# A change to a kernel

A Trainium2 kernel in Tile. Each change is traced through the code before it is run; then its result is given, and at the end why.

## The inputs

From the reference program:

~~~python
D_MODEL = 1024
BATCH = 1
SEQ = 2048
DEPTH = 1
DEC_BATCH = 1
DEC_SEQ = 32
PAST_LEN = 128
CHUNK = 64
WINDOW = 128
WINDOW_CHUNKS = WINDOW // CHUNK
N_HEADS = 8
N_KV_HEADS = 2
HEAD_DIM = 64
GROUP = N_HEADS // N_KV_HEADS
ATTN_DIM = N_HEADS * HEAD_DIM
KV_DIM = N_KV_HEADS * HEAD_DIM
CONV_DIM = 512
CONV_WIDTH = 3
PLE_DIM = 256
ROPE_THETA = 10000.0
EPS = 1e-6
NEG = -1e30
SPLIT_SIZES = (ATTN_DIM, KV_DIM, KV_DIM, ATTN_DIM, CONV_DIM, CONV_DIM, CONV_DIM, CONV_DIM, D_MODEL, D_MODEL)
IN_DIM = 2 * ATTN_DIM + 2 * KV_DIM + 4 * CONV_DIM + 2 * D_MODEL
kernel_name = "hybrid_swa_sink_shortconv_stream_step"
_drawn_inputs = setup_inputs
def setup_inputs(seed: int = 0) -> dict:
    key = jax.random.key(seed)
    ks = jax.random.split(key, 20)
    f32 = jnp.float32
    L = min(WINDOW, PAST_LEN)
    nrm = lambda k_, shape, s: jax.random.normal(k_, shape, f32) * s
    return {
        "x_prompt": nrm(ks[0], (BATCH, SEQ, D_MODEL), 1.0),
        "x_sample": nrm(ks[1], (DEC_BATCH, DEC_SEQ, D_MODEL), 1.0),
        "p_prompt": nrm(ks[2], (DEPTH, BATCH, SEQ, PLE_DIM), 1.0),
        "p_sample": nrm(ks[3], (DEPTH, DEC_BATCH, DEC_SEQ, PLE_DIM), 1.0),
        "cache_k": nrm(ks[4], (DEPTH, DEC_BATCH, L, N_KV_HEADS, HEAD_DIM), 1.0),
        "cache_v": nrm(ks[5], (DEPTH, DEC_BATCH, L, N_KV_HEADS, HEAD_DIM), 1.0),
        "state_conv": nrm(ks[6], (DEPTH, DEC_BATCH, CONV_WIDTH - 1, CONV_DIM), 1.0),
        "ln_g": 1.0 + nrm(ks[7], (DEPTH, D_MODEL), 0.05),
        "w_in": nrm(ks[8], (DEPTH, D_MODEL, IN_DIM), D_MODEL ** -0.5),
        "q_norm_g": 1.0 + nrm(ks[9], (DEPTH, HEAD_DIM), 0.05),
        "k_norm_g": 1.0 + nrm(ks[10], (DEPTH, HEAD_DIM), 0.05),
        "sink": nrm(ks[11], (DEPTH, N_HEADS), 0.5),
        "conv_w": nrm(ks[12], (DEPTH, CONV_WIDTH, CONV_DIM), CONV_WIDTH ** -0.5),
        "w_attn_out": nrm(ks[13], (DEPTH, ATTN_DIM, D_MODEL), ATTN_DIM ** -0.5),
        "w_conv_out": nrm(ks[14], (DEPTH, CONV_DIM, D_MODEL), CONV_DIM ** -0.5),
        "w_o": nrm(ks[15], (DEPTH, D_MODEL, D_MODEL), D_MODEL ** -0.5),
        "w_ple_gate": nrm(ks[16], (DEPTH, D_MODEL, D_MODEL), D_MODEL ** -0.5),
        "w_ple_proj": nrm(ks[17], (DEPTH, PLE_DIM, D_MODEL), PLE_DIM ** -0.5),
    }
def setup_inputs(seed=0):
    import zlib
    import numpy as np
    out = dict(_drawn_inputs(seed))
    spreads = {}
    factors = {'q_norm_g': 8.0, 'sink': 64.0}
    for name, (base, spread) in spreads.items():
        noise = np.random.default_rng([zlib.crc32(name.encode()), seed]).standard_normal(out[name].shape)
        drawn = base * np.exp(spread * noise) if base else spread * noise
        out[name] = __import__('jax').numpy.asarray(drawn.astype(out[name].dtype))
    for name, factor in factors.items():
        out[name] = (out[name] * factor).astype(out[name].dtype)
    return out
~~~

## The kernel

This version passes the check below. Parts that the changes do not touch are left out, as marked.

~~~python
from contextlib import ExitStack
import concourse.bass as bass
import concourse.tile as tile
from concourse import mybir
from concourse._compat import with_exitstack
F32 = mybir.dt.float32
F32R = mybir.dt.float32r
AF = mybir.ActivationFunctionType
ALU = mybir.AluOpType
AX = mybir.AxisListType
P = 128
D = 1024
TP = 2048
TS = 32
TT = TP + TS
KT = 8
HALVES = [(0, 512), (1024, 528)]
QM = 528
# ... lines 19 to 22 left out
NV = 8
NC = 2 * P + 34
WB = 5
WARM = 5
AHEAD = 2
KP = 41
# ... lines 29 to 32 left out
UQ, UGA, UC, UM, UY, UO, UPG, UPP = 0, 6, 10, 26, 42, 50, 58, 66
@with_exitstack
def tile_hybrid_stream_step(ctx: ExitStack, tc: tile.TileContext, x, xT, pT, wu, consts, rope, ckT, cv_dup,
                            ck_raw, cv_raw, yT, kpo, vpo, cpo, kso, vso, cso):
    nc = tc.nc
    add, sub, mul = ALU.add, ALU.subtract, ALU.mult
    const = ctx.enter_context(tc.tile_pool(name="const", bufs=1))
    wp = ctx.enter_context(tc.tile_pool(name="wp", bufs=WB))
    tp = ctx.enter_context(tc.tile_pool(name="tp", bufs=15))
    dram = ctx.enter_context(tc.tile_pool(name="dram", bufs=1, space=bass.MemoryType.DRAM))
    psp = ctx.enter_context(tc.tile_pool(name="psp", bufs=8, space=bass.MemoryType.PSUM))
# ... lines 44 to 46 left out
        return psp.tile([P, 512], F32, tag="ps", name=name)
    def tmp(name, dt=F32, cols=W):
        return tp.tile([P, cols], dt, tag="t", name=name)
    def scratch(name, cols=TT):
        return dram.tile([P, cols], F32, tag=name, name=name)
# ... lines 52 to 56 left out
    sinks_sb = cst[:, 2 * P + 12:2 * P + 14]
# ... lines 58 to 61 left out
    ones = ctile([P, 1], "ones")
    nc.gpsimd.memset(ones, 1.0)
    halo = ctile([P, 4, 2], "halo")
    nc.gpsimd.memset(halo, 0.0)
    halo_out = ctile([P, 4, 2], "halo_out")
# ... lines 67 to 73 stand in the diff
    def size(ap):
        n = 1
        for d in ap.shape[1:]:
            n *= d
        return n
    def cost(key, op, kw):
        if op == "dma_start":
            return 0.9 if kw.get("accum_op") is not None else 0.57 if key == "G" else 0.42
        n = size(kw["out"])
        if key == "T":
            return max(0.109, 0.00044 * n + 0.0064)
        if key == "S":
            return 0.2 + 0.00082 * n + (0.13 if kw.get("accum_out") is not None else 0.0)
        if key == "G":
            return 2.03 if kw.get("op") == ALU.pow else 0.35 + 0.0021 * n
# ... lines 89 to 112 left out
    eV, eS, eG, eT, eY = [Engine(*x) for x in (("V", nc.vector), ("S", nc.scalar), ("G", nc.gpsimd), ("T", nc.tensor),
# ... lines 114 to 117 left out
    def free(tag, n=1):
        live[tag] -= n
        assert live[tag] >= 0, tag
# ... lines 121 to 127 left out
    def go(g, us=None, need=None, rank=0):
        def step():
            fin[0] = now[0]
            try:
                need = next(g)
            except StopIteration:
                return
            if need is None:
                at(fin[0] - 0.1, step, None, rank)
            else:
                at(fin[0] + SEM, step, need, rank)
        at(now[0] if us is None else us, step, need, rank)
# ... lines 140 to 155 left out
        now[0], banks[0], wire[0] = 0.0, 0, None
# ... lines 157 to 167 left out
    def split(hi, lo, src):
        nc.scalar.copy(out=hi, in_=src)
        nc.vector.tensor_tensor(out=lo, in0=src, in1=hi.bitcast(F32), op=sub)
# ... lines 171 to 178 left out
    G = len(groups)
# ... lines 180 to 220 left out
    NB = len(BLOCKS)
    BO = {UO: (2, 1, 6, 7, 5, 3, 4), UPG: (1, 6, 7, 5, 3, 2, 4)}
    NA = [((4, 5, 6, 7, 0, 1, 2, 3), (0, 4, 1, 5, 2, 6, 3, 7))[b % 2] for b in range(NB)]
# ... lines 224 to 245 left out
    worder = []
# ... lines 247 to 251 left out
    for kind, b, n, *p in plan:
        key = {"B": (kind, b, n, *p), "yB": ("q", 0, UY + n, 1), "pp": ("pp", b, n // 2),
               "yA": ("q", b, UY + n, 0)}[kind]
        if key not in worder:
            worder.append(key)
    wsum = {g: dram.tile([P, 4, 4, P], F32, tag=f"ws{g}", name=f"ws{g}") for g in range(G)}
    WS = {7: 0, 5: 1, 6: 2, 3: 3}
    raw_of, made, used = {}, [], [0]
    raws = [0]
    ahead, raws_ahead = [4], [2]
    def quad(name):
        return wp.tile([P, 4, P], F32, tag="wf", name=name, bufs=8)
    def load_quad(u, s, name):
        t = quad(name)
        nc.sync.dma_start(out=t, in_=wu[u, :, 4 * s:4 * s + 4, :])
        return t
    sums = {}
    def make_sums(g):
        _, _, u1, u2 = groups[g]
        a11, a21, a22, a12 = [load_quad(u, s, f"a{g}_{i}") for i, (u, s) in
                              enumerate(((u1, 0), (u2, 0), (u2, 1), (u1, 1)))]
        sc = quad(f"sc{g}")
        nc.vector.tensor_tensor(out=sc, in0=a11, in1=a21, op=add)
        nc.vector.tensor_tensor(out=a21, in0=a21, in1=a22, op=add)
        nc.vector.tensor_tensor(out=a11, in0=a11, in1=a21, op=add)
        nc.vector.tensor_tensor(out=a12, in0=a12, in1=a11, op=add)
# ... lines 278 to 299 stand in the diff
        if key[0] == "pp":
            return UPP + key[2] // 2, key[2] % 2
        if key[0] == "B" and key[4] not in WS:
            u = key[2] + key[3]
            return {1: (u, 0), 2: (u, 1), 4: (u + 4, 1)}[key[4]]
        return None
    def load_w(i):
        key = worder[i]
# ... lines 308 to 313 left out
        _, h, g, p = key
        _, _, u1, u2 = groups[g]
# ... lines 316 to 368 left out
    xpool = tc.tile_pool(name="xpool", bufs=22)
    xp = xpool.__enter__()
    X = {}
    def row(name, dt=F32):
        return kp.tile([P, QM], dt, tag="k", name=name)
    def xrow(name, dt=F32):
        return xp.tile([P, QM], dt, tag="x", name=name)
# ... lines 376 to 394 left out
        nc.scalar.copy(out=rb[:, :min(q, 512)], in_=rps[0][:, :min(q, 512)])
# ... lines 396 to 419 left out
    B, T = {}, {}
    q0 = HALVES[0][1]
# ... lines 422 to 509 left out
    def consume(h, g, r, j, t, pss):
        kind, n, _, _ = groups[g]
# ... lines 512 to 567 left out
        else:
            s = conv[h, n]
            s["B" if r == 0 else "g", j] = t
            def gate(jj):
                th = tmp(f"tg{h}_{n}_{jj}")
                v = s["g", jj]
                nc.scalar.activation(out=th[:, :q], in_=v[:, :q], func=AF.Tanh, scale=0.5)
                nc.vector.scalar_tensor_tensor(out=v[:, :q], in0=th[:, :q], scalar=1.0, in1=v[:, :q], op0=add, op1=mul)
# ... lines 576 to 597 left out
    def run_set(gs, p, q):
# ... lines 599 to 608 left out
        ps = s.pop(b) if q in "BDC" else s[b]
        xh, xl = X["l", p, QS[q]]
        for j in range(2):
# ... lines 612 to 615 left out
            cols = slice(j * m, (j + 1) * m)
# ... lines 617 to 648 left out
    def run(todo):
# ... lines 650 to 656 left out
        for key in todo:
# ... lines 658 to 664 left out
        for (h, g, _), pss in zip(todo, banks):
# ... lines 666 to 668 left out
            def copy(name):
                t = tmp(f"{name}{h}_{g}")
                for ps, (c0, cn) in zip(pss, subs):
                    nc.scalar.copy(out=t[:, c0:c0 + cn], in_=ps[:, :cn])
                return t
# ... lines 674 to 726 left out
    def hilo0(h, lo, src, key, after=None):
        yield {"@": "S"}
        eS.copy(out=h, in_=src)
        yield {"@": "V"}
        eV.tensor_tensor(out=lo, in0=src, in1=h.bitcast(F32), op=sub)
# ... lines 732 to 737 left out
        eY.dma_start(out=t[:, :512], in_=pT[k * P:(k + 1) * P, 512 * b:512 * b + 512])
# ... lines 739 to 743 left out
        eY.dma_start(out=raw, in_=wu[UPP + h // 2, :, 4 * (h % 2):4 * (h % 2) + 4, :])
# ... lines 745 to 748 left out
        eY.dma_start(out=cst, in_=consts)
        yield {}
        eV.tensor_scalar(out=qkg_sb[:, 0], in0=qkg_sb[:, 0], scalar1=SCALE, scalar2=None, op0=mul)
    def x_row(j, k):
        v = B[k // 4, j, k % 4] = xrow(f"b{j}_{k}")
        eY.dma_start(out=v[:, :q0], in_=xT[k * P:(k + 1) * P, j * q0:(j + 1) * q0])
        yield {"k": 1, "@": "S"}
        sq = row(f"sq{j}_{k}")[:, :q0]
        eS.activation(out=sq, in_=v[:, :q0], func=AF.Square, scale=1.0 / 32.0)
# ... lines 758 to 779 left out
        eV.tensor_scalar(out=rs[:, :4], in0=pr[:, :4], scalar1=EPS, scalar2=None, op0=add)
        yield {}
        free("ps")
        eG.tensor_tensor(out=rs[:, :4], in0=rs[:, :4], in1=nhalf[:, :4], op=ALU.pow)
        yield {"@": "V"}
        dg = const.tile([P, 5, P], F32, tag="dg", name=f"dg0_{j}", bufs=1)
        eV.tensor_copy(out=dg[:, :4], in_=rs[:, :4].unsqueeze(2).to_broadcast([P, 4, P]))
# ... lines 787 to 793 left out
        eS.copy(out=rb[:, :q0], in_=rps[:, :q0])
# ... lines 795 to 819 left out
        eV.scalar_tensor_tensor(out=v, in0=v, scalar=lng_sb[:, k + 4 * s:k + 4 * s + 1], in1=rb0[j][:, :q0], op0=mul, op1=mul)
    def combos(k):
        b11, b12, b22 = [B[x][:, :q0] for x in ((0, 0, k), (0, 1, k), (1, 1, k))]
        T[k] = xrow(f"T1_{k}")
        yield {"@": "V"}
        eV.tensor_tensor(out=T[k][:, :q0], in0=b11, in1=b12, op=sub)
        yield {"@": "V"}
        eV.scalar_tensor_tensor(out=b11, in0=T[k][:, :q0], scalar=-1.0, in1=b22, op0=mul, op1=sub)
# ... lines 828 to 831 left out
        src = B[0, 1, k] if p == 7 else T[k]
# ... lines 833 to 842 left out
    def sums0():
# ... lines 844 to 848 left out
        sc = quad("sc0")
# ... lines 850 to 861 left out
        _, h, g, p = worder[i]
        t = quad(f"wr{i}")
        eY.dma_start(out=t, in_=wu[groups[g][2], :, 4 * (p - 1):4 * p, :])
# ... lines 865 to 873 left out
        src = raw_of.pop(i)
        yield {"@": "S"}
        eS.copy(out=w[:, 0], in_=src)
        yield {"@": "V"}
        eV.tensor_tensor(out=w[:, 1], in0=src, in1=w[:, 0].bitcast(F32), op=sub)
# ... lines 879 to 896 left out
    def wait0(keys, ps=0):
# ... lines 898 to 909 left out
        ps = bank(f"pp{b}_{n}")
# ... lines 911 to 923 left out
        eS.mul(out=t[:, :512], in_=ps, mul=0.5)
        yield {}
        free("ps")
        eG.dma_start(out=z_pp[n][:, 512 * b:512 * b + 512], in_=t[:, :512])
# ... lines 928 to 932 left out
        for key in todo:
# ... lines 934 to 951 left out
        for j, key in enumerate(todo):
# ... lines 953 to 971 left out
        eV.tensor_tensor(out=t[:, :q0], in0=ps[:, :q0], in1=t[:, :q0], op=add)
# ... lines 973 to 995 left out
    with tc.manual_schedule():
# ... lines 997 to 1001 left out
        now[0] = 0.9
# ... lines 1003 to 1015 left out
        while events or todo_loads:
            idle()
            if not (set(live) - {"w", "tmp", "ps", "k"} and events) and not todo_loads and not events:
                break
    raws[0] = len(made)
    ahead[0] = WB
    gone[0] = used[0]
    at_step = {x: i for i, todo in enumerate(steps) for x in todo}
    refills = {}
    pairs_ = [gs for gs in sets if len(gs) == 2]
    for p, at_ in ((2, (0, G - 1, 2)), (1, (1, pairs_[1], 2, "E")), (6, (1, pairs_[3], 2, "E")), (7, (1, pairs_[5], 2, "E")),
                 (5, (1, pairs_[7], 2, "E")), (3, (1, pairs_[9], 2, "E")), (4, (1, sets[0][1], 6))):
# ... lines 1028 to 1034 stand in the diff
            continue
        if todo[0][:2] == (0, 0) and todo[0][2] in (3, 4):
            make_x(todo[0][2])
        run(todo)
        if todo[0] == (1, G - 1, 6):
# ... lines 1040 to 1043 left out
        if i in prep:
            next(X1, None)
        if todo[0] in sums_at:
            quad_sums(*sums_at[todo[0]])
# ... lines 1048 to 1056 left out
    xpool.__exit__(None, None, None)
    att_ = tc.tile_pool(name="att", bufs=1, reuse_waits="tile")
    att = att_.__enter__()
    sm_ = tc.tile_pool(name="sm", bufs=2, reuse_waits="tile")
    sm = sm_.__enter__()
    def atile(shape, name):
        return att.tile(shape, F32R, tag=name, name=name)
    KH, KL = atile([P, 2, 5 * P], "KH"), atile([P, 2, 5 * P], "KL")
    KSH, KSL = atile([P, 2, P + TS], "KSH"), atile([P, 2, P + TS], "KSL")
    VH, VL = atile([P, NV, P], "VH"), atile([P, NV, P], "VL")
    VSH, VSL = atile([P, 3, P], "VSH"), atile([P, 3, P], "VSL")
    for v in (VH, VL, VSH, VSL):
        nc.gpsimd.memset(v.bitcast(F32), 0.0)
    sq = att.tile([P, 10, 65], F32, tag="sq", name="sq")
    nc.gpsimd.memset(sq, EPS)
    restart()
    order[0] = lambda e: e[:3]
    def sink_attention(name, ng, lhs, krhs, cn, e_out, norm, keys, sk, done, last, lag):
        GG = 2 * ng
        SS = []
        for kv in range(2):
            s = bank(f"S_{name}_{kv}").rearrange("p (g c) -> p g c", g=2)
            kh, kl = krhs(kv)
            for j in range(ng):
                eT.matmul(out=s[:, j, :cn], lhsT=lhs(kv, j), rhs=kh, start=True, stop=False)
                eT.matmul(out=s[:, j, :cn], lhsT=lhs(kv, j), rhs=kl, start=False, stop=True)
            SS.append(s)
        if last:
            free("qs")
        yield {}
        for kv in range(2):
            eS.copy(out=SS[kv][:, :ng, cn:cn + 1], in_=sk[:, kv * ng:(kv + 1) * ng].unsqueeze(2))
        yield {}
        nmax = sm.tile([P, 4], F32, tag="nmax", name=f"nm_{name}")
        for kv in range(2):
            eV.tensor_reduce(out=nmax[:, kv * ng:(kv + 1) * ng], in_=SS[kv][:, :ng, :cn + 1],
                            axis=AX.X, op=ALU.max, negate=True)
        yield {}
        se = sm.tile([P, 4], F32, tag="se", name=f"se_{name}")
        for kv in range(2):
            for j in range(ng):
                g = kv * ng + j
                eS.activation(out=e_out(kv, j), in_=SS[kv][:, j, :cn + 1], func=AF.Exp, bias=nmax[:, g:g + 1],
# ... lines 1100 to 1104 left out
        eV.reciprocal(out=se[:, :GG], in_=se[:, :GG])
        yield {}
        for kv in range(2):
            for j in range(ng):
                g = kv * ng + j
                for src, dst in norm(kv, j):
                    eS.activation(out=dst, in_=src, func=AF.Copy, scale=se[:, g:g + 1])
            if kv == 0:
                yield None
        fin[0] += lag
        yield {"ps": 2, "ph": 1}
        w = ng * P
        pts, parts = [], []
        for q0 in range(0, len(keys), 512 // w):
            qs = keys[q0:q0 + 512 // w]
            pp = bank(f"PT_{name}_{q0}")
            for i, (ins, kp_, vh, vl) in enumerate(qs):
# ... lines 1122 to 1129 stand in the diff
                while e < len(qs) and qs[e][1] == qs[i][1]:
                    e += 1
                n = qs[i][1]
                parts.append((ph[:n, i * w:e * w], pl[:n, i * w:e * w], pp[:n, i * w:e * w]))
                i = e
            pts += [(ph[:n, i * w:(i + 1) * w], pl[:n, i * w:(i + 1) * w], vh[:n], vl[:n])
                    for i, (_, n, vh, vl) in enumerate(qs)]
        yield {}
        free("P")
        for h, _, src in parts:
            eS.copy(out=h, in_=src)
        yield {}
        for x, (h, lo, src) in enumerate(parts):
            if x:
                yield None
            eV.tensor_tensor(out=lo, in0=src, in1=h.bitcast(F32), op=sub)
        yield {"ps": 1}
        free("ps", 2)
        O = bank(f"O_{name}")
        for i, (ph, pl, vh, vl) in enumerate(pts):
            eT.matmul(out=O[:, :w], lhsT=vh, rhs=ph, start=(i == 0), stop=False)
            eT.matmul(out=O[:, :w], lhsT=vl, rhs=ph, start=False, stop=False)
            eT.matmul(out=O[:, :w], lhsT=vh, rhs=pl, start=False, stop=(i == len(pts) - 1))
        yield {}
        free("ph")
# ... lines 1155 to 1159 left out
    left, have = {}, {}
    def attention(e):
        t, n = TILES[e]
        sample = n < P
        g = e - (e > 12)
        b, i = g // 4, g % 4
        out = sample or g == 15
        if sample:
            b, i = 3, 4
        for_blocks = (2, 3) if sample else (b,)
        cols = slice(t, t + n)
        zq = tmp(f"zq{b}_{i}", cols=512).rearrange("p (j c) -> p j c", j=4)
        eY.dma_start(out=zq[:, :, :n], in_=z_q[:, 0:4, cols])
        zkv = tmp(f"zkv{b}_{i}", cols=256).rearrange("p (j c) -> p j c", j=2)
        eY.dma_start(out=zkv[:, :, :n], in_=z_q[:, 4:6, cols])
        cs = sm.tile([P, 2, 64], F32, tag="cs", name=f"cs{b}_{i}")
        eY.dma_start(out=cs[:n], in_=rope[cols])
# ... lines 1177 to 1183 left out
        ab = sm.tile([P, 2, 2, 64], F32, tag="ab", name=f"ab{b}_{i}", bufs=1)
        eG.tensor_tensor(out=ab[:n], in0=cs[:n].unsqueeze(1).to_broadcast([n, 2, 2, 64]),
                        in1=qkg_sb[:n].unsqueeze(2).to_broadcast([n, 2, 2, 64]), op=mul)
        ab_done = fin[0]
        fin[0] = now[0]
# ... lines 1189 to 1192 left out
        for h0, hn, src in q3:
            eS.activation(out=sq[:n, h0:h0 + hn, 0:64], in_=src[:n], func=AF.Square, scale=SCALE)
        tt = sm.tile([P, 10, 2, 64], F32, tag="tt", name=f"tt{b}_{i}", bufs=1)
        qr = sm.tile([P, 8, 64], F32, tag="qr", name=f"qr{b}_{i}", bufs=1)
        kn = sm.tile([P, 2, 64], F32, tag="kn", name=f"kn{b}_{i}", bufs=1)
        kr = sm.tile([P, 2, 2, 64], F32, tag="kr", name=f"kr{b}_{i}", bufs=1)
        fin[0] = max(fin[0], ab_done)
        yield {"tmp": 1} if out else {}
        for q, (h0, hn, src) in enumerate(q3):
            eV.tensor_tensor(out=tt[:n, h0:h0 + hn], in0=src[:n].unsqueeze(2).to_broadcast([n, hn, 2, 64]),
                            in1=ab[:n, q].unsqueeze(1).to_broadcast([n, hn, 2, 64]), op=mul)
        pv = pkv[:, P:2 * P]
        nch, ch = (1, n) if sample else (2, 64)
        vs = []
        for c in range(nch):
            dh, dl = (VSH[:, 2], VSL[:, 2]) if sample else [v[:, (8 * b + 2 * i + c) % NV] for v in (VH, VL)]
            for v in range(2):
                dst = (slice(v * ch, (v + 1) * ch), slice(v * 64, v * 64 + 64))
                vs.append((dh[dst], dl[dst], pv[c * ch:(c + 1) * ch, v * 64:v * 64 + 64]))
        ss = sm.tile([P, 10], F32, tag="ss", name=f"ss{b}_{i}")
        eV.tensor_reduce(out=ss[:n], in_=sq[:n], axis=AX.X, op=add)
        ss_done = fin[0]
        for h, _, src in vs:
            eS.copy(out=h, in_=src)
        if out:
            vo = tmp(f"vo{i}", cols=P)
            eS.copy(out=vo[:n], in_=pv[:n])
            def store_v():
                eG.dma_start(out=vso[P - TS:P] if sample else vpo, in_=vo[:n])
                yield {}
                free("tmp")
            go(store_v(), fin[0] + SEM)
        yield {}
        free("q")
        eG.tensor_tensor(out=ss[:n], in0=ss[:n], in1=nhalf[:n, 0:10], op=ALU.pow)
        pow_done = fin[0]
        for h, lo, src in vs:
            eV.tensor_tensor(out=lo, in0=src, in1=h.bitcast(F32), op=sub)
        fin[0] = busy["V"]
        yield {}
        free("ps", 2)
        for d in (0, 32):
            for o, h in ((kn, slice(8, 10)), (qr, slice(0, 8))):
                eV.tensor_tensor(out=o[:n, :, d:d + 32], in0=tt[:n, h, 0, d:d + 32], in1=tt[:n, h, 1, 32 - d:64 - d], op=add)
        fin[0] = max(pow_done, busy["V"])
        yield {}
        eV.tensor_tensor(out=kr[:n], in0=kn[:n].unsqueeze(2).to_broadcast([n, 2, 2, 64]),
                        in1=ss[:n, 8:10].unsqueeze(2).unsqueeze(3).to_broadcast([n, 2, 2, 64]), op=mul)
        eV.tensor_tensor(out=qr[:n], in0=qr[:n], in1=ss[:n, 0:8].unsqueeze(2).to_broadcast([n, 8, 64]), op=mul)
        if not sample and b > 0 and i == 0:
            for K in (KH, KL):
                eG.tensor_copy(out=K[:, :, 0:P], in_=K[:, :, 4 * P:5 * P])
        yield {"ps": 2, "qs": 1}
        if out:
            ko = kso[P - TS:P] if sample else kpo
            nc.gpsimd.dma_start(out=ko.rearrange("p (h d) -> p h d", h=2), in_=kr[:n, :, 0, :])
        pk = bank(f"pk{b}_{i}")
        for kv in range(2):
            eT.transpose(out=pk[:, kv * P:kv * P + n],
                         in_=kr[:n, kv].rearrange("p s d -> p (s d)"), identity=ident[:n, :n])
        pqt = bank(f"pqt{b}_{i}")
        for j in range(4):
            eT.transpose(out=pqt[:, j * P:j * P + n],
                         in_=qr[:n, 2 * j:2 * j + 2].rearrange("p v d -> p (v d)"), identity=ident[:n, :n])
        yield {}
        free("r")
        pk2 = pk[:, 0:2 * P].rearrange("p (v c) -> p v c", v=2)[:, :, :n]
        kd = slice(P, P + n) if sample else slice((i + 1) * P, (i + 2) * P)
        kh, kl = [K[:, :, kd] for K in ((KSH, KSL) if sample else (KH, KL))]
        ch = n if sample else 64
        qs = sm.tile([P, nch, 2, 4, ch], F32R, tag="qs", name=f"qs{b}_{i}", bufs=1)
        src = pqt.rearrange("p (j a) -> p j a", j=4)[:, :, :n].rearrange("p j (c t) -> p c j t", c=nch)
        half = [(slice(64 * kv, 64 * kv + 64), slice(64 - 64 * kv, 128 - 64 * kv), kv) for kv in range(2)]
        eS.copy(out=kh, in_=pk2)
        for r, _, kv in half:
            eS.copy(out=qs[r, :, kv], in_=src[r])
            yield None
        yield {}
        eV.tensor_tensor(out=kl, in0=pk2, in1=kh.bitcast(F32), op=sub)
        for r, r2, kv in half:
            yield None
            eV.tensor_tensor(out=qs[r2, :, kv], in0=src[r], in1=qs[r, :, kv].bitcast(F32), op=sub)
        yield {"ga": 1, "tmp": 1}
        free("ps", 2)
        ga = tmp(f"ga{b}_{i}", cols=512).rearrange("p (j c) -> p j c", j=4)
        nc.sync.dma_start(out=ga[:, :, :n], in_=z_ga[:, :, cols])
        todo = [nch]
        atile_ = sm.tile([P, 4, P], F32, tag="at", name=f"at{b}_{i}")
        def store_at():
            yield {}
            free("ga")
            free("tmp")
            eY.dma_start(out=z_at[:, :, cols], in_=atile_[:, :, :n])
            yield {}
            for v in for_blocks:
                left[v] -= 1
                if left[v] == 0:
                    for j in range(4):
                        go(ac_rows(v, j), now[0] + j)
        def gate(c0, w):
            def done(O):
                eV.tensor_tensor(out=atile_[:, :, c0:c0 + w], in0=O[:, :4 * w].rearrange("p (j c) -> p j c", j=4),
                                in1=ga[:, :, c0:c0 + w], op=mul)
                todo[0] -= 1
                if todo[0] == 0:
                    free("v")
                    go(store_at())
            return done
        def chunk(c):
            m = 8 * b + 2 * i + c
            lo = max(0, 2 - m)
            w0 = (2 * i + c) * 64
            E = sm.tile([P, 2, 2, 194], F32, tag="E", name=f"E{m}")
            Pb = sm.tile([P, 2, 3, 2, 64], F32, tag="P", name=f"P{m}")
            keys = []
            for e in range(lo, 3):
                v = (m - 2 + e) % NV
                keys.append(([Pb[:, j, e].rearrange("p v c -> p (v c)") for j in range(2)], P, VH[:, v], VL[:, v]))
            cn = 192 - 64 * lo
            yield from sink_attention(
                f"{m}", 2, lambda kv, j: qs[:, c, kv, 2 * j:2 * j + 2, :].rearrange("p a b -> p (a b)"),
                lambda kv: (KH[:, kv, w0 + 64 * lo:w0 + 192], KL[:, kv, w0 + 64 * lo:w0 + 192]), cn,
                lambda kv, j: E[:, j, kv, :cn + 1],
                lambda kv, j: [(E[:, j, kv, :cn].rearrange("p (e c) -> p e c", c=64), Pb[:, j, lo:3, kv, :])],
                keys, sink_sb, gate(c * 64, 64), c == 1 and (lambda: None), 0.9 if b else 0.0)
        def chunk_sample():
            E = tmp("Es", cols=2 * (P + TS + 2)).rearrange("p (v c) -> p v c", v=2)
            Ps = tmp("Ps", cols=320)
            Pm = Ps[:, 0:256].rearrange("p (a v c) -> p a v c", a=2, v=2)
            keys = [([Ps[:, e * P:e * P + m]], m, VSH[:, e], VSL[:, e]) for e, m in ((0, P), (1, P), (2, 64))]
            yield from sink_attention(
                "s", 1, lambda kv, j: qs[:, 0, kv].rearrange("p a b -> p (a b)"),
                lambda kv: (KSH[:, kv, :], KSL[:, kv, :]), P + TS,
                lambda kv, j: E[:, kv, 0:P + TS + 1], lambda kv, j: [
                    (E[:, kv, 0:P].rearrange("p (a c) -> p a c", a=2), Pm[:, :, kv, :]),
                    (E[:, kv, P:P + TS], Ps[:, 256 + kv * TS:256 + (kv + 1) * TS])],
                keys, sinks_sb, gate(0, n), lambda: free("tmp", 2), 0.9)
        yield {}
        if sample:
            go(chunk_sample(), None, {"ps": 2, "P": 1, "tmp": 2})
        else:
            for c in range(2):
                go(chunk(c), now[0] + GAP * c, {"ps": 2, "P": 1})
    acs = {}
# ... lines 1337 to 1345 left out
    def hilo(scale, h, lo, src, nt, key, release=None):
        h, lo, src = h[:, :nt], lo[:, :nt], src[:, :nt]
        if scale == 1.0:
            eS.copy(out=h, in_=src)
        else:
            eS.activation(out=h, in_=src, func=AF.Copy, scale=scale)
        yield {}
        if scale == 1.0:
            eV.tensor_tensor(out=lo, in0=src, in1=h.bitcast(F32), op=sub)
        else:
            eV.scalar_tensor_tensor(out=lo, in0=src, scalar=scale, in1=h.bitcast(F32), op0=mul, op1=sub)
        yield {}
        have[key] = True
        if release:
            release()
    def load_cache():
        kc = tmp("kc", cols=2 * P).rearrange("p (v c) -> p v c", v=2)
        eG.dma_start(out=kc, in_=ckT)
        vc = tmp("vc", cols=2 * P).rearrange("p (c f) -> p c f", c=2)
        eG.dma_start(out=vc, in_=cv_dup)
        nc.gpsimd.dma_start(out=kso[0:P - TS], in_=ck_raw[TS:P])
        nc.gpsimd.dma_start(out=vso[0:P - TS], in_=cv_raw[TS:P])
        yield {}
        eS.copy(out=KSH[:, :, 0:P], in_=kc)
        rr = [slice(v * 64, v * 64 + 64) for v in range(2)]
        for r in rr:
            eS.copy(out=VSH[r, 0:2, r], in_=vc[r, :, r])
        yield {}
        eV.tensor_tensor(out=KSL[:, :, 0:P], in0=kc, in1=KSH[:, :, 0:P].bitcast(F32), op=sub)
        for r in rr:
            eV.tensor_tensor(out=VSL[r, 0:2, r], in0=vc[r, :, r], in1=VSH[r, 0:2, r].bitcast(F32), op=sub)
        yield {}
        free("tmp", 2)
    def load_rows(u, name, src, b):
        t0, nt = blk(b)[:2]
        u[name] = (row if name == "tk" else tmp)(f"{name}{b}_{u['n']}")
        eY.dma_start(out=u[name][:, :nt], in_=src[:, t0:t0 + nt])
    units = []
    def unit(b, n, name, ws_, act, loads, done):
        units.append(dict(b=b, n=n, kind=name, name=f"{name}{b}_{n}", w=ws_, act=act, loads=loads, done=done, got=0))
    def put(dst, t, b, then=None):
        t0, nt = blk(b)[:2]
        eY.dma_start(out=dst[:, t0:t0 + nt], in_=t[:, :nt])
# ... lines 1389 to 1392 left out
    def done_yB(u, ps, c0, cn, end):
        tb, b = u["tb"], u["b"]
        eV.scalar_tensor_tensor(out=tb[:, c0:c0 + cn], in0=tb[:, c0:c0 + cn], scalar=1.0, in1=ps[:, :cn],
# ... lines 1396 to 1398 left out
        if end:
            go(put(z_t[1][u["n"]], tb, b, drop()))
    def done_pp(u, ps, c0, cn, end):
        eS.mul(out=u["pp"][:, c0:c0 + cn], in_=ps[:, :cn], mul=0.5)
# ... lines 1403 to 1411 left out
        eV.scalar_tensor_tensor(out=tk[:, c0:c0 + cn], in0=tk[:, c0:c0 + cn], scalar=1.0, in1=ps[:, :cn],
                               op0=add, op1=mul)
# ... lines 1414 to 1425 left out
    def big_x(s, x, scale):
# ... lines 1427 to 1432 left out
        for p in BO[x]:
            for k in range(4):
# ... lines 1435 to 1437 left out
                yield from wait({6: (1,), 5: (7, 6) if x == UPG else (7, 6, 2), 4: (2, 6)}.get(p, ()), k)
# ... lines 1439 to 1472 left out
    def big_done(u, pss):
# ... lines 1474 to 1477 left out
        def copy(t):
            for ps, c0, cn in pss:
                eS.copy(out=t[:, c0:c0 + cn], in_=ps[:, :cn])
            return t
# ... lines 1482 to 1522 left out
    def big_end(u, i, j, t, tag):
# ... lines 1524 to 1526 left out
        t, cols = t[:, :m], slice(t0, t0 + m)
# ... lines 1528 to 1534 left out
        eS.activation(out=t, in_=t, func=AF.Tanh, scale=0.5)
# ... lines 1536 to 1538 left out
        eV.scalar_tensor_tensor(out=t, in0=t, scalar=1.0, in1=u["pp"][:, :m], op0=add, op1=mul)
# ... lines 1540 to 1546 left out
        eY.dma_start(out=yT[k * P:(k + 1) * P, cols], in_=t)
# ... lines 1548 to 1560 left out
        units.append(dict(b=2 * s + j, n=n, p=p, x=x, s=s, kind="B", name=f"b{s}{x}_{n}_{p}", w=[("B", s, x, n, p)],
                          act=[()] * 4, loads=loads, got=0))
    def run_big(u):
# ... lines 1564 to 1584 left out
        for y, (ps, c0, cn) in enumerate(pss):
            for k in range(4):
                while ("XB", s, x, p, k) not in have or w_ready.get(wi, 1e9) > now[0]:
                    idle()
                hi, lo = [v[:, k] for v in W2[wi]]
# ... lines 1590 to 1622 left out
        eY.dma_start(out=t[:, :nt], in_=src[:, t0:t0 + nt])
# ... lines 1624 to 1635 left out
    def load_conv(b):
        for c in range(4):
            go(split_rows(0.5, lambda c=c: conv_pair(b, c), z_y[c], ("yc", b, c), b), now[0] + c, {"tmp": 1})
# ... lines 1639 to 1641 left out
    W2 = {i: (made[i][:, 0], made[i][:, 1]) for i in range(used[0], len(made))}
    w_ready = {i: 0.5 for i in W2}
    room = {"w": WB - len(W2), "wf": 8}
    n_load, n_split, landed = [raws[0]], [len(made)], {i: 3.0 for i in range(raws[0])}
    room["wf"] -= raws[0] - len(made)
    def w_of(key, u):
        if key not in widx:
            i = used[0]
            assert worder[i] == key, (worder[i], key)
            used[0] += 1
            widx[key] = i
        return widx[key]
    def w_over(key):
        widx.pop(key)
        def give():
            room["w"] += 1
        at(now[0] + 0.5, give, None, -4)
    def split_w(i):
        w = wp.tile([P, 2, 4, P], F32R, tag="w", name=f"w{i}")
        W2[i] = h, lo = w[:, 0], w[:, 1]
        src = raw_of.pop(i)
        eS.copy(out=h, in_=src)
        yield {}
        eV.tensor_tensor(out=lo, in0=src, in1=h.bitcast(F32), op=sub)
        yield {}
        w_ready[i] = now[0]
        room["wf"] += 1
    x_at, load_at = [0], [0]
    LEAD, LOOK = 2, 11
    def next_loads():
        while load_at[0] < min(x_at[0] + LEAD + 1, len(units)):
            u = units[load_at[0]]
            in_k = sum(name == "tk" for name, _ in u["loads"])
            if not fits({"tmp": len(u["loads"]) - in_k, "k": in_k}) or busy["Y"] > now[0] + 0.5:
                break
            for name, src in u["loads"]:
# ... lines 1678 to 1680 left out
                else:
                    fin[0] = 0.0
                    load_rows(u, name, src, u["b"])
                    u["got"] = max(u["got"], fin[0])
            u["loaded"] = True
# ... lines 1686 to 1721 stand in the diff
    def run_units():
        due()
        for x, u in enumerate(units):
            x_at[0] = x
# ... lines 1726 to 1728 left out
            while not u.get("loaded"):
                idle()
            if u["kind"] == "B":
                run_big(u)
                continue
            for j, (c0, cn) in enumerate(subs):
# ... lines 1735 to 1738 left out
                for i, key in enumerate(u["act"]):
                    wk = u["w"][i // 4]
                    wi = w_of(wk, u)
                    while key not in have or w_ready.get(wi, 1e9) > now[0]:
                        idle()
                    k = i % 4 + (2 * (u["n"] % 2) if wk[0] == "pp" else 0)
                    hi, lo = [v[:, k] for v in W2[wi]]
                    a = operand(key)
                    for e, (w, r) in enumerate(((hi, a[0]), (hi, a[1]), (lo, a[0]))):
                        while begin and begin[0][0] <= work[0]:
                            begin.pop(0)[1]()
# ... lines 1750 to 1755 left out
                go(u["done"](u, ps, c0, cn, j == len(subs) - 1), max(now[0] + SEM, u["got"]), None, -1)
# ... lines 1757 to 1759 left out
            elif u["n"] == (NA[b] if kind == "yA" else range(8))[-1]:
                free("k", 8)
        while events:
            idle(0.5)
    T, t = {}, 0.0
    for u in units:
        T[u["name"]] = t
        t += 3 * len(u["act"]) * sum(0.00044 * cn + 0.0064 for _, cn in blk(u["b"])[2])
    GAP = 7.0
    begin = []
    e1, e2 = T[f"yA1_{NA[1][0]}"], T[f"yA2_{NA[2][0]}"]
    left.update({0: 4, 1: 4, 2: 5, 3: 5})
    for e in range(len(TILES)):
        t = 11 * e if e < 8 else e1 - 30 + (e2 - e1) * (e - 8) / 9
        begin.append((t, lambda e=e: go(attention(e), None, {"z": 1, "tmp": 2})))
    begin.append((T["yB0_6"], lambda: load_p(2)))
    begin.append((T["pp2_0"], lambda: load_p(3)))
    begin.append((T["yB0_0"], lambda: load_conv(3)))
    begin.append((T[f"b0{UPG}_0_2"], lambda: ac_open.add(2)))
    begin.append((T[f"b1{UO}_0_2"], lambda: ac_open.add(3)))
    def big_rows():
        for s in range(2):
            yield from big_x(s, UO, 0.5)
            yield from big_x(s, UPG, 1.0)
    begin.append((T["yA0_4"], lambda: go(big_rows())))
    begin.append((T[f"yA1_{NA[1][0]}"], lambda: go(load_cache(), None, {"tmp": 2})))
    begin.sort(key=lambda x: x[0])
    pump[0] = next_loads
    with tc.manual_schedule():
        run_units()
    sm_.__exit__(None, None, None)
    att_.__exit__(None, None, None)
def _units(w_in, w_a, w_b, w_o, w_pg, w_pp):
# ... lines 1793 to 1797 left out
    q0, k0, v0, ga0, b0, c0, u0, gc0, ma0, mb0 = 0, 512, 640, 768, 1280, 1792, 2304, 2816, 3328, 4352
    cols = heads(q0) + [np.r_[o:o + P] for o in (k0, v0)] + heads(ga0)
    for c in range(4):
        cols += [np.r_[o + c * P:o + (c + 1) * P] for o in (c0, u0, b0, gc0)]
    cols += [np.r_[o + n * P:o + (n + 1) * P] for o in (ma0, mb0) for n in range(8)]
    us = [unit(w_in[:, c]) for c in cols]
# ... lines 1804 to 1829 left out
        np.eye(P, dtype=f),
        np.broadcast_to(np.concatenate([a["q_norm_g"][0], a["k_norm_g"][0]])[None], (P, P)),
        a["ln_g"][0].reshape(KT, P).T,
        np.repeat(sink.reshape(4, 2).T, 64, axis=0),
        np.repeat(sink.reshape(2, 4).T, 32, axis=0),
# ... lines 1835 to 1868 left out
~~~

## The check

Each version is built for the chip and then run in the instruction-level simulator with its race detector on. The run must end, and the outputs must be finite and agree with the reference within bounds. A version can fail by a data race, a semaphore race, a deadlock, NaN or inf, wrong values, a read of memory that it has not written, or a refusal by the build. The simulator fills memory that was never written with NaN and refuses most reads of bytes that still belong to an earlier tile. Tile gives a tile its slot at its first write; tiles of one tag take their slots in the order in which the code first writes them, while other ready work may be reordered; a deadlock over slots is found when the kernel is built.

## Change 1, to the kernel above

~~~diff
--- before.py
+++ after.py
@@ -67,7 +67,7 @@
     now, fin, seq, events = [0.0], [0.0], [0], []
     busy = {"V": 0.0, "S": 0.0, "G": 0.0, "Y": 0.0}
     live = {"ps": 0, "P": 0, "ph": 0, "qs": 0, "q": 0, "r": 0, "z": 0, "ga": 0, "tmp": 0, "wf": 0, "k": 0, "kx": 0, "v": 0}
-    limit = {"ps": 8, "P": 2, "ph": 1, "qs": 1, "q": 1, "r": 1, "z": 1, "ga": 2, "tmp": 15, "wf": 8, "k": KP, "kx": 20, "v": NV // 2 - 1}
+    limit = {"ps": 8, "P": 2, "ph": 2, "qs": 1, "q": 1, "r": 1, "z": 1, "ga": 2, "tmp": 15, "wf": 8, "k": KP, "kx": 20, "v": NV // 2 - 1}
     SEM = 0.15
     order = [lambda e: (e[1], e[0], e[2])]
     banks, pump, wire, floor = [0], [lambda: None], [None], [2]
@@ -278,22 +278,17 @@
         sums[g] = {7: sc, 5: a21, 6: a11, 3: a12, 4: a22}
         for p, i in WS.items():
             nc.gpsimd.dma_start(out=wsum[g][:, i], in_=sums[g][p])
-    quad_sum = {(x, n): dram.tile([P, 4, 2, 4 * P], F32, tag=f"qs{x}_{n}", name=f"qs{x}_{n}") for x in (UO, UPG) for n in range(4)}
-    def high(name):
-        return xp.tile([P, 512], F32R, tag="kh", name=name, bufs=4)
+    quad_sum = {(x, n): dram.tile([P, 4, 4, P], F32, tag=f"qs{x}_{n}", name=f"qs{x}_{n}") for x in (UO, UPG) for n in range(4)}
     def quad_sums(x, n):
         t = {}
         for name, u, e in (("a11", n, 0), ("a21", n + 4, 0), ("a22", n + 4, 1), ("a12", n, 1)):
-            t[name] = tmp(f"{name}_{x}_{n}")[:, :512]
-            nc.sync.dma_start(out=t[name].rearrange("p (a b) -> p a b", a=4), in_=wu[x + u, :, 4 * e:4 * e + 4, :])
-        t["sc"] = tmp(f"sc_{x}_{n}")[:, :512]
+            t[name] = tmp(f"{name}_{x}_{n}")[:, :512].rearrange("p (a b) -> p a b", a=4)
+            nc.sync.dma_start(out=t[name], in_=wu[x + u, :, 4 * e:4 * e + 4, :])
+        t["sc"] = tmp(f"sc_{x}_{n}")[:, :512].rearrange("p (a b) -> p a b", a=4)
         for o, v, w in (("sc", "a11", "a21"), ("a21", "a21", "a22"), ("a11", "a11", "a21"), ("a12", "a12", "a11")):
             nc.vector.tensor_tensor(out=t[o], in0=t[v], in1=t[w], op=add)
         for p, o in ((7, "sc"), (5, "a21"), (6, "a11"), (3, "a12")):
-            h, lo = high(f"qh{p}_{x}_{n}"), t[o].bitcast(F32R)
-            split(h, lo, t[o])
-            nc.gpsimd.dma_start(out=quad_sum[x, n][:, WS[p], 0], in_=h.bitcast(F32))
-            nc.gpsimd.dma_start(out=quad_sum[x, n][:, WS[p], 1], in_=t[o])
+            nc.gpsimd.dma_start(out=quad_sum[x, n][:, WS[p]], in_=t[o])
     def raw_key(key):
         if key[0] == "q":
             return key[2:]
@@ -1028,7 +1023,7 @@
         refills[at_step[at_]] = p
     after = {at_step[1, pairs_[9], 2, "C"]: sets[0]}
     after.update({at_step[1, sets[i - 1][-1], 5]: sets[i] for i in range(1, len(sets))})
-    sums_at = {(0, 3 + 2 * (n + 4 * e), 6): (x, n) for n in range(4) for e, x in enumerate((UO, UPG))}
+    sums_at = {(0, 1 + 2 * n + e, 6): (x, n) for n in range(4) for e, x in enumerate((UO, UPG))}
     prep = [at_step[0, g, 7] for g in range(7, G)]
     for i, todo in enumerate(steps):
         if i < NS:
@@ -1122,8 +1117,8 @@
                 for j, src in enumerate(ins):
                     eT.transpose(out=pp[:kp_, i * w + j * P:i * w + (j + 1) * P], in_=src, identity=ident)
             cols = 256 if q0 else 512
-            ph = sm.tile([P, cols], F32R, tag=f"pth{cols}", name=f"pth_{name}_{q0}", bufs=1)
-            pl = sm.tile([P, cols], F32R, tag=f"ptl{cols}", name=f"ptl_{name}_{q0}", bufs=1)
+            ph = sm.tile([P, cols], F32R, tag=f"pth{cols}", name=f"pth_{name}_{q0}", bufs=2)
+            pl = sm.tile([P, cols], F32R, tag=f"ptl{cols}", name=f"ptl_{name}_{q0}", bufs=2)
             i = 0
             while i < len(qs):
                 e = i
@@ -1686,36 +1681,26 @@
             load_at[0] += 1
         while n_load[0] < min(len(worder), used[0] + LOOK) and busy["Y"] < now[0] + 0.5:
             i = n_load[0]
-            if not raw_key(worder[i]):
-                n_load[0] += 1
-                continue
             fin[0] = 0.0
             if room["wf"] < 1:
                 break
             room["wf"] -= 1
             t = quad(f"wr{i}")
-            uu, e = raw_key(worder[i])
-            eY.dma_start(out=t, in_=wu[uu, :, 4 * e:4 * e + 4, :])
+            key = worder[i]
+            if raw_key(key):
+                uu, e = raw_key(key)
+                eY.dma_start(out=t, in_=wu[uu, :, 4 * e:4 * e + 4, :])
+            else:
+                eY.dma_start(out=t, in_=quad_sum[key[2:4]][:, WS[key[4]]])
             raw_of[i] = t
             landed[i] = fin[0] + 0.5
             n_load[0] += 1
         while n_split[0] < len(worder) and room["w"] > 0:
             i = n_split[0]
-            key = worder[i]
-            if raw_key(key):
-                if landed.get(i, 1e9) > now[0] or busy["S"] >= now[0] + (0.3 if i > used[0] + 2 else 1.5):
-                    break
-                room["w"] -= 1
-                go(split_w(i))
-            else:
-                if busy["Y"] >= now[0] + 0.5:
-                    break
-                room["w"] -= 1
-                w = wp.tile([P, 2, 4, P], F32R, tag="w", name=f"w{i}")
-                W2[i] = w[:, 0], w[:, 1]
-                fin[0] = 0.0
-                eY.dma_start(out=w.bitcast(F32).rearrange("p a b c -> p a (b c)"), in_=quad_sum[key[2:4]][:, WS[key[4]]])
-                w_ready[i] = fin[0] + 0.5
+            if landed.get(i, 1e9) > now[0] or busy["S"] >= now[0] + (0.3 if i > used[0] + 2 else 1.5):
+                break
+            room["w"] -= 1
+            go(split_w(i))
             n_split[0] += 1
     work = [0.0]
     last_use = {k: x for x, u in enumerate(units) for k in u["w"]}
~~~

### Trace

1. The diff, hunk by hunk.
   - `limit["ph"]` goes from 1 to 2. This is the Python issue model of phase two.
   - `quad_sum` DRAM tiles become `[P, 4, 4, P]` instead of `[P, 4, 2, 4 * P]`. `high` and its tag `kh` (four slots in `xp`) go. `quad_sums` stores the raw sums and no longer splits them.
   - `sums_at` moves from steps `(0, 3 + 2 * (n + 4 * e), 6)` to `(0, 1 + 2 * n + e, 6)`.
   - `pth512`, `ptl512`, `pth256` and `ptl256` in `sm` go from `bufs=1` to `bufs=2`.
   - `next_loads` loads summed weights into a `wf` quad and sends every key through `split_w`.

2. Shapes of the new sums. `t[o]` is `[P, 4, 128]` and `quad_sum[x, n][:, WS[p]]` is `[P, 4, 128]`, so they match. The loader's `quad` is also `[P, 4, P]`. For key `("B", s, x, n, p)`, `key[2:4]` is `(x, n)` and `key[4]` is p. `raw_key` is None exactly when p is in `WS`, so `WS[key[4]]` is defined: 7, 5, 6, 3 map to 0, 1, 2, 3. All four are written by `for p, o in ((7, "sc"), (5, "a21"), (6, "a11"), (3, "a12"))`.

3. Are the sums the right values? sc = a11 + a21, then a21 = a21 + a22, a11 = a11 + a21, a12 = a12 + a11. These are unchanged. The split used to be made before the store. Now `split_w` computes h as a copy into F32R and lo as src minus h, which is the same arithmetic. The DRAM words are F32 on both sides. Values agree.

4. Does the new schedule cover all sums? For n 0..3 and e 0..1, the group is 1 + 2n + e: 1, 2, 3, 4, 5, 6, 7, 8. These are eight distinct keys and none is overwritten. The old keys ran 3, 5, ..., 17, so groups up to 17 exist. Whether each `(0, g, 6)` is the first of a `todo` rests on unseen lines; the old form needed the same for odd groups only. If a group were paired, its sum could be skipped and its DRAM tile read unwritten. `pairs_` consists of entries in `sets`, and the pass order of half 0 is not printed, so this stays open but weak.

5. Tmp slots in phase one. Each call takes five tiles of tag `t` out of 15 and finishes with them inside the call, after four adds and four stores. The first writes are the four loads and then `sc`. Only long-held rows could block them. The call frees its own tiles through instructions that follow in code order and need no later tmp, so no cycle is visible.

6. Order of DRAM store and load. The stores are on the Pool queue and the phase-two loads on the SP queue. The Trainium skill's DMA page says that only a completion semaphore orders two DMAs. Both go through the same Tile-tracked `dram.tile`, so the write-to-read dependency gets its wait.

7. `wf` accounting. Every load takes one of eight, and `split_w` returns one after the subtraction. `n_load` advances in worder order and `n_split` follows in the same order, so the oldest quad is always the next to be split. `room["w"]` is returned by `w_over`. With `LOOK` 11 the loader stops at eight outstanding quads, and the splitter needs only the first. `landed.get(i)` is set for every i now, since no key is skipped. No cycle.

8. `ph` = 2. At most two chunks hold `ph`, because its limit is 2. Each asks for `{"ps": 2, "ph": 1}` and then for one bank more before `free("ps", 2)`. Two chunks hold four banks and ask for a fifth or sixth, out of eight. The `pp` and `yB` projections free their banks without waiting for attention; a `yA` projection takes its bank before it waits for attention's `ac` rows. With two slots per tag and two holders, a slot's previous user is the chunk before last, whose `free("ph")` follows its O matmuls. Closed.

9. Space in phase two. `sm` grows by 2048 + 2048 + 1024 + 1024 = 6144 bytes per partition. The removed `kh` (4 × 2048) lived in `xp`, which is closed before `att` opens, so it gives phase two nothing. The sum has to be formed.
   - `tp`: 15 tiles of `W` columns. `th[:, :q]` and `copy` handle the 528-wide half, so `W` is at least 528: 15 × 2112 = 31680.
   - `wp`: 5 × 4096 + 8 × 2048 = 36864.
   - `kp`: its opening line is left out. `limit["k"]` is `KP` = 41 rows of `QM`: 41 × 2112 = 86592, if the pool matches its limit.
   - `att`: 10240 + 2560 + 8192 + 3072 + 2624 (2600 padded) = 26688.
   - `sm` without the transposed tiles: nmax 64, se 64, cs 1024, ab 1024, tt 5120, qr 2048, kn 512, kr 1024, ss 128, qs 4096, at 4096, E 6208, P 6144 = 31552.
   - `pth`/`ptl`: formerly 6144, now 12288.
   - const: cst 1184, dg 2560, ones, halo and halo_out 96, nhalf at least 64 = 3904.

10. Total after: 31680 + 36864 + 86592 + 26688 + 31552 + 12288 + 3904 = 229568 bytes. Before: 223424. The skill's SBUF page gives 224 KiB active, which is 229376. The new total is 192 bytes over the physical partition before any hidden tile or descriptor scratch. The old total left 5952 bytes.

11. Check on that sum. The former 223424 exceeds the 208 KiB that the skill calls usable after scratch, yet that version passes. So either the scratch is smaller in this build or `kp` is smaller than 41 rows. `row` is still used for `tk` under `limit["k"]` in phase two, which argues for 41 rows. Without 32-byte padding the sum would fall by about 188 bytes, still leaving nothing for other constants or scratch. The estimate points to no space, with `kp` as the unseen term.

12. Weighing. The data path of the sums, the key indices and the slot counts close. The open suspicion of step 4 is a possible fault at run time. The fault of step 9 comes first, at build time: doubled `pth`/`ptl` tiles in a phase that the printed lines already fill to within 6 KiB. The forecast is a refusal for lack of SBUF space, with the uncertainty resting on the hidden opening of `kp`.

Verdict before the run: the build refuses it (chance of passing: 36 in 100).

### Result

The version was refused by the build.

~~~text
ValueError: Not enough space for pool "sm" with 42.8125 kb per partition, max_allocated=0 in MemoryType.SB. There was 37.875 kb per partition left
  Pool allocated at kernel.py:1056
  line 1845, in kernel: tile_hybrid_stream_step(tc, **args)
~~~

## Trying a fix

Step 9 found it: its `sm` sum, 31552 + 12288 = 43840 bytes, is the message's 42.8125 kb, against 37.875 kb left. Single `pth`/`ptl` slots make 37696, or 36.8125 kb; `limit["ph"]` must then be 1, or two holders would share one slot.

~~~diff
--- before.py
+++ after.py
@@ -68,5 +68,5 @@
     busy = {"V": 0.0, "S": 0.0, "G": 0.0, "Y": 0.0}
     live = {"ps": 0, "P": 0, "ph": 0, "qs": 0, "q": 0, "r": 0, "z": 0, "ga": 0, "tmp": 0, "wf": 0, "k": 0, "kx": 0, "v": 0}
-    limit = {"ps": 8, "P": 2, "ph": 2, "qs": 1, "q": 1, "r": 1, "z": 1, "ga": 2, "tmp": 15, "wf": 8, "k": KP, "kx": 20, "v": NV // 2 - 1}
+    limit = {"ps": 8, "P": 2, "ph": 1, "qs": 1, "q": 1, "r": 1, "z": 1, "ga": 2, "tmp": 15, "wf": 8, "k": KP, "kx": 20, "v": NV // 2 - 1}
     SEM = 0.15
     order = [lambda e: (e[1], e[0], e[2])]
@@ -1118,6 +1118,6 @@
                     eT.transpose(out=pp[:kp_, i * w + j * P:i * w + (j + 1) * P], in_=src, identity=ident)
             cols = 256 if q0 else 512
-            ph = sm.tile([P, cols], F32R, tag=f"pth{cols}", name=f"pth_{name}_{q0}", bufs=2)
-            pl = sm.tile([P, cols], F32R, tag=f"ptl{cols}", name=f"ptl_{name}_{q0}", bufs=2)
+            ph = sm.tile([P, cols], F32R, tag=f"pth{cols}", name=f"pth_{name}_{q0}", bufs=1)
+            pl = sm.tile([P, cols], F32R, tag=f"ptl{cols}", name=f"ptl_{name}_{q0}", bufs=1)
             i = 0
             while i < len(qs):
~~~

The pool `sm` falls to 36.8125 kb and fits with 1.0625 kb over. One holder of `ph` matches one slot per tag, as before the change. The raw sums, the moved `sums_at` and the single path through `split_w` stay. They are the remaining risk: the build stopped before judging them, and a skipped sum step or a queue order that closes a cycle over the `wf` slots could still show. The printed counts speak against both. Chance of passing: 77 in 100.

The patched version passed the check.

The run confirms that the patched version builds and passes in the simulator; it was not run on a chip. The patch cures the fault by restoring the single `pth`/`ptl` slots and `limit["ph"]`, so it gives up the overlap of two `ph` holders but keeps the new sums path. "`limit["ph"]` must then be 1, or two holders would share one slot" is false: Tile would not give both the slot at once but make the later holder wait for the earlier one's last use, or the build would report a deadlock over slots. Single slots for `E` and `at` would free 5152 bytes, but this is untested.

## Why change 1 failed

The deciding rule comes from the message and the tile shapes: a pool must fit in the bytes per partition that the open pools leave. Before the change, single transposed tiles kept `sm` within them, with 1088 bytes to spare. Removing the four `kh` slots could not help, since `xpool.__exit__` closes `xp` before `att` and `sm` open.

On a chip. The build refuses this version, so no program exists and nothing reaches a chip.

The trace in hindsight. Step 9 decided it, since its parts of `sm` hold exactly. At least two figures are false. Step 10's "The old total left 5952 bytes" should be 1088, since 38784 - 37696 = 1088. Step 10's "192 bytes over the physical partition" understates the shortfall, which is 5056 bytes. Both are off by the same 4864 bytes, a net difference that the printed lines do not explain. The doubt in step 4 over `sums_at` did not come true: the patched version keeps the moved steps and passed, with no read of an unwritten sum. Steps 4 and 11, and the `W` and `kp` terms of step 9, rested on left-out lines. The patched version takes back the doubled slots of step 8.

To carry over. When a change doubles `bufs` on tags of a pool opened late, add the tag sizes in bytes and compare the growth with the slack of the pools open at that moment; space freed in a pool already closed by then counts for nothing.
